# Reordering the sample-state update and the gating and squaring of y on the scalar and vector engines, in the per-group SSD loop

A Trainium2 kernel in raw Bass, reviewed for correctness before it was run.

## The reference

~~~python
import jax
import jax.numpy as jnp
from jax import lax
import numpy as np
D_MODEL = 1024
BATCH = 1
SEQ = 1024
DEPTH = 1
DEC_BATCH = 8
DEC_SEQ = 8
PAST_LEN = 1024
PAGE_SIZE = 128
ATTN_GROUPS = ((128, 1), (512, 4), (2048, 16))
N_ATTN_GROUPS = len(ATTN_GROUPS)
HEADS_PER_GROUP = 8
HEAD_DIM = 64
A_WIDTH = HEADS_PER_GROUP * HEAD_DIM
ATTN_SCALE = HEAD_DIM ** -0.5
SSD_EXPAND = 2
D_INNER = SSD_EXPAND * D_MODEL
SSD_HEAD_DIM = 64
SSD_HEADS = D_INNER // SSD_HEAD_DIM
SSD_GROUPS = 4
SSD_HEADS_PER_GROUP = SSD_HEADS // SSD_GROUPS
SSD_STATE = 128
CONV_W = 4
CONV_DIM = D_INNER + 2 * SSD_GROUPS * SSD_STATE
SSD_CHUNK = 128
D_FF = ((8 * D_MODEL + 3 * 256 - 1) // (3 * 256)) * 256
N_IN = 3 * N_ATTN_GROUPS * A_WIDTH + D_INNER + CONV_DIM + SSD_HEADS + 2 * D_MODEL
RMS_EPS = 1e-6
kernel_name = 'hybrid_dilated_attn_ssd_step'
def rmsnorm(x, w):
    xf = x.astype(jnp.float32)
    y = xf * lax.rsqrt(jnp.mean(xf * xf, axis=-1, keepdims=True) + RMS_EPS)
    return (y * w.astype(jnp.float32)).astype(x.dtype)
def gated_group_rmsnorm(y, z, w):
    g = y.astype(jnp.float32) * jax.nn.silu(z.astype(jnp.float32))
    shp = g.shape
    g = g.reshape(shp[:-1] + (SSD_GROUPS, shp[-1] // SSD_GROUPS))
    g = g * lax.rsqrt(jnp.mean(g * g, axis=-1, keepdims=True) + RMS_EPS)
    return (g.reshape(shp) * w.astype(jnp.float32)).astype(y.dtype)
def split_in(u):
    lead = u.shape[:-1]
    heads = lambda t: t.reshape(lead + (HEADS_PER_GROUP, HEAD_DIM))
    qkv = []
    off = 0
    for _ in range(N_ATTN_GROUPS):
        q = heads(u[..., off:off + A_WIDTH])
        k = heads(u[..., off + A_WIDTH:off + 2 * A_WIDTH])
        v = heads(u[..., off + 2 * A_WIDTH:off + 3 * A_WIDTH])
        qkv.append((q, k, v))
        off += 3 * A_WIDTH
    z = u[..., off:off + D_INNER]
    off += D_INNER
    xbc = u[..., off:off + CONV_DIM]
    off += CONV_DIM
    dt_raw = u[..., off:off + SSD_HEADS]
    off += SSD_HEADS
    gate_raw = u[..., off:off + 2 * D_MODEL]
    return qkv, z, xbc, dt_raw, gate_raw
def masked_softmax_stats(s, valid):
    s = jnp.where(valid, s, -jnp.inf)
    m = jnp.max(s, axis=-1, keepdims=True)
    p = jnp.exp(s - m)
    den = jnp.sum(p, axis=-1, keepdims=True)
    return p / den, (m + jnp.log(den))[..., 0]
def dilated_attn_prompt(q, k, v, window, dil):
    b, l, h, e = q.shape
    band = window // dil
    span = dil * band
    lp = -(-l // span) * span
    nb = lp // span
    def to_blocks(t):
        t = jnp.pad(t, ((0, 0), (0, lp - l), (0, 0), (0, 0)))
        t = t.reshape(b, lp // dil, dil, h, e).transpose(0, 2, 1, 3, 4)
        return t.reshape(b, dil, nb, band, h, e)
    def with_prev(t):
        prev = jnp.pad(t, ((0, 0), (0, 0), (1, 0), (0, 0), (0, 0), (0, 0)))[:, :, :-1]
        return jnp.concatenate([prev, t], axis=3)
    qb = to_blocks(q)
    kk = with_prev(to_blocks(k))
    vv = with_prev(to_blocks(v))
    s = jnp.einsum('brnqhe,brnkhe->brnhqk', qb, kk).astype(jnp.float32) * ATTN_SCALE
    qi = jnp.arange(band)[:, None]
    ki = jnp.arange(2 * band)[None, :]
    dist = qi + band - ki
    band_ok = (dist >= 0) & (dist <= band)
    blk = jnp.arange(nb)[:, None, None]
    valid = band_ok[None] & ((blk > 0) | (ki[None] >= band))
    p, lse = masked_softmax_stats(s, valid[None, None, :, None])
    o = jnp.einsum('brnhqk,brnkhe->brnqhe', p.astype(v.dtype), vv)
    lse = lse.transpose(0, 1, 2, 4, 3)
    def from_blocks(t):
        t = t.reshape((b, dil, lp // dil) + t.shape[4:])
        t = jnp.moveaxis(t, 1, 2).reshape((b, lp) + t.shape[3:])
        return t[:, :l]
    return from_blocks(o), from_blocks(lse)
def dilated_attn_sample(q, kv_all, past_rows, window, dil):
    b, s_len, h, e = q.shape
    nk = window // dil + 1
    idx = past_rows + jnp.arange(s_len)[:, None] - dil * jnp.arange(nk)[None, :]
    valid = idx >= 0
    g = jnp.take(kv_all, jnp.maximum(idx, 0).reshape(-1), axis=1).reshape(b, s_len, nk, 2, h, e)
    s = jnp.einsum('bshe,bskhe->bshk', q, g[:, :, :, 0]).astype(jnp.float32) * ATTN_SCALE
    p, lse = masked_softmax_stats(s, valid[None, :, None, :])
    o = jnp.einsum('bshk,bskhe->bshe', p.astype(q.dtype), g[:, :, :, 1])
    return o, lse
def merge_dilation_groups(outs, lses):
    w = jax.nn.softmax(jnp.stack(lses, axis=0), axis=0)
    o = jnp.einsum('gblh,gblhe->blhe', w, jnp.stack(outs, axis=0).astype(jnp.float32))
    return o.reshape(o.shape[:2] + (A_WIDTH,))
def ssd_chunked(x, dt, a, bm, cm, s0):
    b, l = x.shape[:2]
    q = min(SSD_CHUNK, l)
    lp = -(-l // q) * q
    nc = lp // q
    def chunks(t):
        t = jnp.pad(t.astype(jnp.float32), ((0, 0), (0, lp - l)) + ((0, 0),) * (t.ndim - 2))
        return jnp.moveaxis(t.reshape((b, nc, q) + t.shape[2:]), 1, 0)
    xs = (chunks(x), chunks(dt), chunks(bm), chunks(cm))
    causal = jnp.tril(jnp.ones((q, q), dtype=bool))
    def step(s, inp):
        xc, dtc, bc, cc = inp
        cum = jnp.cumsum(dtc * a, axis=1)
        seg = cum[:, :, None] - cum[:, None, :]
        decay = jnp.exp(jnp.where(causal[None, :, :, None, None], seg, -jnp.inf))
        cb = jnp.einsum('btgn,bsgn->btsg', cc, bc)
        w = cb[..., None] * decay * dtc[:, None]
        y = jnp.einsum('btsgh,bsghp->btghp', w, xc)
        y = y + jnp.einsum('btgn,bghpn->btghp', cc, s) * jnp.exp(cum)[..., None]
        to_end = jnp.exp(cum[:, -1:] - cum) * dtc
        s = jnp.exp(cum[:, -1])[..., None, None] * s + jnp.einsum('bsgh,bsghp,bsgn->bghpn', to_end, xc, bc)
        return s, y
    s_fin, ys = lax.scan(step, s0.astype(jnp.float32), xs)
    y = jnp.moveaxis(ys, 0, 1).reshape((b, lp) + x.shape[2:])[:, :l]
    return y, s_fin
def layer(x, kv_past, conv_prev, ssm_prev, p):
    b, l, _ = x.shape
    h = rmsnorm(x, p['pre_mix_norm'])
    u = h @ p['w_in']
    qkv, z, xbc, dt_raw, gate_raw = split_in(u)
    outs, lses, new_kv = [], [], []
    for gi, (window, dil) in enumerate(ATTN_GROUPS):
        q, k, v = qkv[gi]
        kv_new = jnp.stack([k, v], axis=2)
        if kv_past is None:
            o, lse = dilated_attn_prompt(q, k, v, window, dil)
            keep = min(window, l)
            new_kv.append(kv_new[:, l - keep:])
        else:
            past = kv_past[gi].astype(kv_new.dtype)
            rows = past.shape[1]
            kv_all = jnp.concatenate([past, kv_new], axis=1)
            o, lse = dilated_attn_sample(q, kv_all, rows, window, dil)
            new_kv.append(kv_all[:, kv_all.shape[1] - rows:])
        outs.append(o)
        lses.append(lse)
    a_out = merge_dilation_groups(outs, lses).astype(x.dtype)
    conv_in = jnp.concatenate([conv_prev.astype(x.dtype), xbc], axis=1)
    conv = p['conv_b']
    for i in range(CONV_W):
        conv = conv + conv_in[:, i:i + l] * p['conv_w'][i]
    conv = jax.nn.silu(conv)
    new_conv = conv_in[:, conv_in.shape[1] - (CONV_W - 1):]
    xs = conv[..., :D_INNER].reshape(b, l, SSD_GROUPS, SSD_HEADS_PER_GROUP, SSD_HEAD_DIM)
    bm = conv[..., D_INNER:D_INNER + SSD_GROUPS * SSD_STATE].reshape(b, l, SSD_GROUPS, SSD_STATE)
    cm = conv[..., D_INNER + SSD_GROUPS * SSD_STATE:].reshape(b, l, SSD_GROUPS, SSD_STATE)
    dt = jax.nn.softplus(dt_raw.astype(jnp.float32) + p['dt_bias'].astype(jnp.float32))
    dt = dt.reshape(b, l, SSD_GROUPS, SSD_HEADS_PER_GROUP)
    a = -jnp.exp(p['a_log'].astype(jnp.float32)).reshape(SSD_GROUPS, SSD_HEADS_PER_GROUP)
    s0 = ssm_prev.reshape(b, SSD_GROUPS, SSD_HEADS_PER_GROUP, SSD_HEAD_DIM, SSD_STATE)
    y, s_new = ssd_chunked(xs, dt, a, bm, cm, s0)
    d_skip = p['d_skip'].astype(jnp.float32).reshape(SSD_GROUPS, SSD_HEADS_PER_GROUP)
    y = y + d_skip[:, :, None] * xs.astype(jnp.float32)
    y = gated_group_rmsnorm(y.reshape(b, l, D_INNER).astype(x.dtype), z, p['ssd_norm'])
    a_proj = a_out @ p['w_attn_out']
    b_proj = y @ p['w_ssd_out']
    gate_a = jax.nn.sigmoid(gate_raw[..., :D_MODEL])
    gate_b = jax.nn.sigmoid(gate_raw[..., D_MODEL:])
    mixed = (gate_a * a_proj + gate_b * b_proj) @ p['w_out']
    x = x + rmsnorm(mixed, p['post_mix_norm'])
    h2 = rmsnorm(x, p['pre_ffn_norm'])
    gu = h2 @ p['w_up']
    f = (jax.nn.silu(gu[..., :D_FF]) * gu[..., D_FF:]) @ p['w_down']
    x = x + rmsnorm(f, p['post_ffn_norm'])
    ssm_out = s_new.reshape(b, SSD_HEADS, SSD_HEAD_DIM, SSD_STATE).astype(x.dtype)
    return x, new_kv, new_conv, ssm_out
def setup_inputs(seed: int = 0) -> dict:
    key = jax.random.key(seed)
    ks = jax.random.split(key, 26)
    f32 = jnp.float32
    nrm = lambda k, shape, scale: jax.random.normal(k, shape, f32) * scale
    kv_shape = lambda w: (DEPTH, DEC_BATCH, min(w, PAST_LEN), 2, HEADS_PER_GROUP, HEAD_DIM)
    dt0 = jnp.exp(jax.random.uniform(ks[9], (DEPTH, SSD_HEADS), f32, np.log(1e-3), np.log(1e-1)))
    return {
        'x_prompt': nrm(ks[0], (BATCH, SEQ, D_MODEL), 1.0),
        'x_sample': nrm(ks[1], (DEC_BATCH, DEC_SEQ, D_MODEL), 1.0),
        'cache_kv_w128': nrm(ks[2], kv_shape(ATTN_GROUPS[0][0]), 1.0),
        'cache_kv_w512': nrm(ks[3], kv_shape(ATTN_GROUPS[1][0]), 1.0),
        'cache_kv_w2048': nrm(ks[4], kv_shape(ATTN_GROUPS[2][0]), 1.0),
        'state_conv': nrm(ks[5], (DEPTH, DEC_BATCH, CONV_W - 1, CONV_DIM), 1.0),
        'state_ssm': nrm(ks[6], (DEPTH, DEC_BATCH, SSD_HEADS, SSD_HEAD_DIM, SSD_STATE), 0.5),
        'pre_mix_norm': 1.0 + nrm(ks[7], (DEPTH, D_MODEL), 0.05),
        'w_in': nrm(ks[8], (DEPTH, D_MODEL, N_IN), D_MODEL ** -0.5),
        'conv_w': nrm(ks[10], (DEPTH, CONV_W, CONV_DIM), CONV_W ** -0.5),
        'conv_b': nrm(ks[11], (DEPTH, CONV_DIM), 0.02),
        'dt_bias': dt0 + jnp.log(-jnp.expm1(-dt0)),
        'a_log': jnp.log(jax.random.uniform(ks[12], (DEPTH, SSD_HEADS), f32, 1.0, 16.0)),
        'd_skip': 1.0 + nrm(ks[13], (DEPTH, SSD_HEADS), 0.1),
        'ssd_norm': 1.0 + nrm(ks[14], (DEPTH, D_INNER), 0.05),
        'w_attn_out': nrm(ks[15], (DEPTH, A_WIDTH, D_MODEL), A_WIDTH ** -0.5),
        'w_ssd_out': nrm(ks[16], (DEPTH, D_INNER, D_MODEL), D_INNER ** -0.5),
        'w_out': nrm(ks[17], (DEPTH, D_MODEL, D_MODEL), D_MODEL ** -0.5),
        'post_mix_norm': 1.0 + nrm(ks[18], (DEPTH, D_MODEL), 0.05),
        'pre_ffn_norm': 1.0 + nrm(ks[19], (DEPTH, D_MODEL), 0.05),
        'w_up': nrm(ks[20], (DEPTH, D_MODEL, 2 * D_FF), D_MODEL ** -0.5),
        'w_down': nrm(ks[21], (DEPTH, D_FF, D_MODEL), D_FF ** -0.5),
        'post_ffn_norm': 1.0 + nrm(ks[22], (DEPTH, D_MODEL), 0.05),
    }
def reference(x_prompt, x_sample, cache_kv_w128, cache_kv_w512, cache_kv_w2048, state_conv, state_ssm,
              pre_mix_norm, w_in, conv_w, conv_b, dt_bias, a_log, d_skip, ssd_norm,
              w_attn_out, w_ssd_out, w_out, post_mix_norm, pre_ffn_norm, w_up, w_down, post_ffn_norm):
    yp, ys = x_prompt, x_sample
    pk0, pk1, pk2, pconv, pssm = [], [], [], [], []
    sk0, sk1, sk2, sconv, sssm = [], [], [], [], []
    for li in range(DEPTH):
        p = {
            'pre_mix_norm': pre_mix_norm[li], 'w_in': w_in[li], 'conv_w': conv_w[li], 'conv_b': conv_b[li],
            'dt_bias': dt_bias[li], 'a_log': a_log[li], 'd_skip': d_skip[li], 'ssd_norm': ssd_norm[li],
            'w_attn_out': w_attn_out[li], 'w_ssd_out': w_ssd_out[li], 'w_out': w_out[li],
            'post_mix_norm': post_mix_norm[li], 'pre_ffn_norm': pre_ffn_norm[li], 'w_up': w_up[li],
            'w_down': w_down[li], 'post_ffn_norm': post_ffn_norm[li],
        }
        b_p = yp.shape[0]
        conv0 = jnp.zeros((b_p, CONV_W - 1, CONV_DIM), yp.dtype)
        ssm0 = jnp.zeros((b_p, SSD_HEADS, SSD_HEAD_DIM, SSD_STATE), jnp.float32)
        yp, kvp, cvp, smp = layer(yp, None, conv0, ssm0, p)
        past = (cache_kv_w128[li], cache_kv_w512[li], cache_kv_w2048[li])
        ys, kvs, cvs, sms = layer(ys, past, state_conv[li], state_ssm[li], p)
        pk0.append(kvp[0]); pk1.append(kvp[1]); pk2.append(kvp[2]); pconv.append(cvp); pssm.append(smp)
        sk0.append(kvs[0]); sk1.append(kvs[1]); sk2.append(kvs[2]); sconv.append(cvs); sssm.append(sms)
    kv_w128_prompt = jnp.stack(pk0, axis=0)
    kv_w512_prompt = jnp.stack(pk1, axis=0)
    kv_w2048_prompt = jnp.stack(pk2, axis=0)
    conv_prompt = jnp.stack(pconv, axis=0)
    ssm_prompt = jnp.stack(pssm, axis=0)
    kv_w128_sample = jnp.stack(sk0, axis=0)
    kv_w512_sample = jnp.stack(sk1, axis=0)
    kv_w2048_sample = jnp.stack(sk2, axis=0)
    conv_sample = jnp.stack(sconv, axis=0)
    ssm_sample = jnp.stack(sssm, axis=0)
    return (yp, ys, kv_w128_prompt, kv_w512_prompt, kv_w2048_prompt, conv_prompt, ssm_prompt,
            kv_w128_sample, kv_w512_sample, kv_w2048_sample, conv_sample, ssm_sample)
_drawn_inputs = setup_inputs
def setup_inputs(seed=0):
    import zlib
    import numpy as np
    out = dict(_drawn_inputs(seed))
    spreads = {}
    factors = {}
    for name, (base, spread) in spreads.items():
        noise = np.random.default_rng([zlib.crc32(name.encode()), seed]).standard_normal(out[name].shape)
        drawn = base * np.exp(spread * noise) if base else spread * noise
        out[name] = jnp.asarray(drawn.astype(out[name].dtype))
    for name, factor in factors.items():
        out[name] = (out[name] * factor).astype(out[name].dtype)
    return out
~~~

## The kernel before

This version passed the check below.

Parts that the change does not touch are left out, as marked.

~~~python
from contextlib import ExitStack
import concourse.bass as bass
from concourse import mybir
ACT = mybir.ActivationFunctionType
ALU = mybir.AluOpType
AX = mybir.AxisListType
F32 = mybir.dt.float32
F32R = mybir.dt.float32r
ds = bass.ds
P = 128
D = 1024
KD = D // P
SEQ = 1024
DB, DS = 8, 8
NS = DB * DS
T = SEQ + NS
NT = SEQ // P
PAST = 1024
HEADS, E_ = 8, 64
AW = HEADS * E_
ASC = E_ ** -0.5
GROUPS = ((128, 1), (512, 4), (2048, 16))
ROWS = tuple(min(w, PAST) for w, _ in GROUPS)
NG = len(GROUPS)
NJ = AW // P
DI = 2 * D
SG = 4
SH = 32
HG = SH // SG
NST = 128
XT = DI // SG // P
CONVD = DI + 2 * SG * NST
CT = CONVD // P
CW = 4
FF = 2816
FT = FF // P
# ... lines 37 to 40 left out
EPS = 1e-6
NEG = -1e30
TH = ((0, 384), (384, 736), (736, T))
PW = CW - 1 + SEQ
SW = CW - 1 + DS
CWID = PW + DB * SW
U_SSD = 2
GT = 2
SSD_USES = 2 + 2 * XT + GT + 1 + KD
U_ATT = U_SSD + SG * SSD_USES
NGC = 2 * KD - GT * SG
U_SAM = U_ATT + NJ * NG * 3 + 3
U_PROJ = U_SAM + DB
U_OUT = U_PROJ + KD
U_FF = U_OUT + KD
FF_USES = 4 + KD
U_LAST = U_FF + (FT // 2 - 1) * FF_USES + 4
C_DT = 0
C_SSD = 1
WSSD = ((0, 2), (2, 2), (4, 1), (5, 1), (6, 1), (7, 1))
SSD_CH = 2 + 2 * XT + GT + len(WSSD)
C_ATT = C_SSD + SG * SSD_CH
C_GATE = C_ATT + NJ * NG * 3
C_PROJ = C_GATE + NGC
C_OUT = C_PROJ + KD // 2
C_FF = C_OUT + KD
RAW, SPL = 2, 3
def trunk(nc, x_prompt, x_sample, cache0, cache1, cache2, state_conv, state_ssm, pre_mix_norm, w_in,
# ... lines 69 to 73 left out
    with ctx:
        def scratch(name, shape):
            return nc.dram_tensor(name, shape, F32, kind="Internal").ap()
        def sem(name):
            return ctx.enter_context(nc.semaphore(name))
# ... lines 79 to 161 left out
        epsq = small[:, 104:104 + NT + 1]
        xs = at("xs", [P, XT, T], off=X1)
        zs = at("zs", [P, XT, T], off=X1 + XT * T * 4)
        yH = at("yH", [P, XT, T], F32R, off=X1 + XT * T * 4)
        yL = at("yL", [P, XT, T], F32R, off=X1)
# ... lines 167 to 182 left out
        bm = at("bm", [P, DB // 2, P], off=scan0 + 2 * 4096)
        (cr0, cr1, s0t), _ = region(T0, "ssd", [("cr0", [P, HG, P], F32), ("cr1", [P, HG, P], F32), ("s0t", [P, DB, P], F32)])
        cumrow = [cr0, cr1]
        xbt = at("xbt", [P, XT + 1, P], off=T0 + 3 * T * 4)
# ... lines 187 to 226 left out
        WOR = SPL + 1
# ... lines 228 to 237 left out
        ps = [ctx.enter_context(nc.psum_tensor(f"ps{i}", [P, 512], F32)) for i in range(8)]
        G, A = ps[0:3], ps[3:8]
        TRIO = [(A[0], A[1]), (A[2], A[3]), (G[0], G[1])]
        SEQ_JOBS = [("r", 0)] + [job for i in range(1, NT + 1) for job in (("r", i), ("x", i - 1))] + [("x", NT)]
        SEQ_JOBS.insert(SEQ_JOBS.index(("x", 6)) + 1, ("p", 0))
        JR = [SEQ_JOBS.index(("r", i)) for i in range(NT + 1)]
        JX = [SEQ_JOBS.index(("x", i)) for i in range(NT + 1)]
        JP = SEQ_JOBS.index(("p", 0))
        XG = [0, 1, 1, 2, 2, 2, 3, 3, 3]
        DTB = [A[4], G[2], A[4]]
        OUT_POS = [list(range(KD)), list(range(KD)), [WOR] + [q for q in range(KD) if q != WOR]]
        RING6 = [G[0], G[1], G[2], A[0], A[1], A[2]]
        RING = [G[0], G[1], G[2], A[0]]
        PAIR = [(A[1], A[2]), (A[3], A[4])]
        LAST = [(c, m) for c in range(3) for m in range(KD)]
        TAIL = {**{n: [("x", n)] for n in range(9)}, 9: [("n", 0)], 10: [("f", 0)], 11: [("n", 1)], 12: [("f", 1)], 13: [("n", 2)],
                18: [("f", 2)], 20: [("f", 3)], 22: [("f", 4)], 23: [("f", t) for t in range(5, 9)]}
        TAIL_DVE = (7, 8)
        JOBS = [job for n in range(24) for job in TAIL.get(n, [])]
# ... lines 257 to 336 left out
        el_done, w_done, xe_done, b_ready, d_step = sem("el_done"), sem("w_done"), sem("xe_done"), sem("b_ready"), sem("d_step")
        y_ready, yev_done, cmbm = sem("y_ready"), sem("yev_done"), sem("cmbm")
        s0_in = [sem("s0_in0"), sem("s0_in1")]
        s0_tr, s0t_dve, s0t_act, s0_up, s0_new, ssm_out = sem("s0_tr"), sem("s0t_dve"), sem("s0t_act"), sem("s0_up"), sem("s0_new"), sem("ssm_out")
        st_ready, st_ev, st_out = sem("st_ready"), sem("st_ev"), sem("st_out")
        zs_silu, gate_done, ysq_ready, yH_ready, yL_ready = sem("zs_silu"), sem("gate_done"), sem("ysq_ready"), sem("yH_ready"), sem("yL_ready")
        ysum_done, ysum_smp, yH_smp, acc_step = sem("ysum_done"), sem("ysum_smp"), sem("yH_smp"), sem("acc_step")
        acc_zero, acc_add, ba_out = sem("acc_zero"), sem("acc_add"), sem("ba_out")
        MG = 13
        ZG = [(m, c) for m in range(XT) for c in range(3)]
        NCH = NT + 1
        OUT_ORDER = [(m, c) for m in range(4) for c in range(2)] + [(m, 2) for m in range(4)] + [(m, c) for m in range(4, KD) for c in range(3)]
        COPIES = (((2, 0, 256),), ((2, 256, 256),), ((2, 512, 256),), ((2, 768, 240), (2, 1008, 8)),
                  ((1, 0, 256),), ((1, 256, 240), (1, 496, 8)), ((0, 0, 112), (0, 112, 8)))
        assert all(sum(n for part in COPIES for g, _, n in part if g == gr) == ROWS[gr] - DS for gr in range(NG))
        DSTEPS = [1] + [2] * 8
        DSUM = sum(DSTEPS)
        EL, WD = 2 * NT - 1, NCH + NT - 1
        FILL = {(b, s): n for b in range(DB - 1) for s, n in enumerate((2, 2, 9, 1, 1, 2))}
# ... lines 356 to 609 left out
        def _(pool):
# ... lines 611 to 666 left out
            def spread_xe(g, c):
                pool.wait_ge(a_copied, g * 2 * NCH + 2 * (c + 1))
                pool.tensor_tensor(xe[:, :].rearrange("p (h e) -> p h e", e=64),
                                   xtok[:, :].rearrange("p (h e) -> p h e", e=64),
                                   tokg[:, c, 2, :].unsqueeze(2).to_broadcast([P, HG, 64]), ALU.mult).then_inc(xe_done, 1)
            def pair_rows(g):
                pool.wait_ge(conv_done, g * 6 + 6)
                alone(pool)
                pool.tensor_copy(xbt[:, 0:XT, :].rearrange("p m (s n) -> p m s n", s=2),
                                 xs[:, :, SEQ:T].unsqueeze(2).to_broadcast([P, XT, 2, NS]))
                pool.tensor_copy(xbt[:, XT, :].rearrange("p (s n) -> p s n", s=2),
                                 bc[:, 0, SEQ:T].unsqueeze(1).to_broadcast([P, 2, NS])).then_inc(xe_done, 1)
            def used(k, g):
                return g * SSD_USES + (U_SSD + (k + 1 if k < SG_W else SG_W + 1 + sum(WSSD[k - SG_W])))
            SG_W = 2 + 2 * XT + GT
# ... lines 682 to 793 left out
        def _(act):
            def evac(c, u, pieces):
                act.wait_ge(g_ready[c], u)
                for k, (dst, src) in enumerate(pieces):
                    ins = act.copy(dst, src)
                ins.then_inc(g_free[c], 1)
            def roots(n, u, blocks):
# ... lines 801 to 820 left out
            for i in range(NT + 2):
                if i <= NT:
# ... lines 823 to 828 left out
                    if i < NT:
                        act.wait_ge(xt_ps, JR[i] + 1)
                        act.copy(acc8[:, 4:8, i * P:(i + 1) * P], TRIO[JR[i] % 3][1][:, :].rearrange("p (f n) -> p f n", f=4)).then_inc(xt_act, 1)
                if i >= 1:
                    t = i - 1
                    act.wait_ge(xt_ps, JX[t] + 1)
                    b = TRIO[JX[t] % 3]
                    if t < NT:
                        for h in range(2):
                            ins = act.copy(hH[:, 4 * h:4 * h + 4, t * P:(t + 1) * P], b[h][:, :].rearrange("p (f n) -> p f n", f=4))
                        ins.then_inc(hH_ready, 1)
                    else:
                        act.copy(hH[:, :, SEQ:T], b[0][:, :].rearrange("p (f n) -> p f n", f=KD)).then_inc(hH_ready, 1)
                if i in (5, 8):
                    dt_part((i - 5) // 3)
# ... lines 844 to 876 left out
            def conv_dst(m):
                return bc[:, m, :] if m < 2 else xs[:, m - 2, :]
            with act.Fori(0, SG) as g:
                def conv_silu(m):
# ... lines 881 to 890 left out
                def z_part(k):
                    m, c = ZG[k]
                    evac(c, g * SSD_USES + (U_SSD + 7 + m), [(cols(zs[:, m, :], c), gap(c))])
                def copy_in(c):
                    o, n = chunk(c)
                    act.wait_ge(a_ready, g * NCH + c + 1)
                    if c:
                        act.wait_ge(b_ready, g * NT + c)
                    act.copy(xtok[:, :], A[0][:, :]).then_inc(a_copied, 1)
                    act.copy(bcb[:, 0:P + n], A[1][:, 0:P + n]).then_inc(a_copied, 1)
                def carried(c):
                    act.wait_ge(cr_in[c % 2], g * (80 if c % 2 == 0 else 64) + 16 * (c // 2 + 1))
# ... lines 903 to 905 left out
                def decay(c):
                    o, n = chunk(c)
                    if 1 <= c < NT:
                        carried(c)
                    act.wait_ge(seg_done, g * NCH + c + 1)
                    for h in range(HG):
                        ins = act.activation(dec[c % 2][0:n, h, 0:n], dec[c % 2][0:n, h, 0:n], ACT.Exp, bias=tokg[0:n, c, 0, h:h + 1], scale=1.0)
                    ins.then_inc(exp_done, 1)
                    if c < NT:
                        if c >= 2:
                            act.wait_ge(d_step, g * DSUM + sum(DSTEPS[:c - 1]))
                        act.activation(elg[:, c % 2, :], cumrow[c % 2][:, :, P - 1], ACT.Exp).then_inc(el_done, 1)
                    if c + 2 < NCH:
                        act.wait_ge(el_done, g * EL + 2 * c + 1)
                        load_cumrow(c + 2)
                def load_s0(hp):
                    act.dma_start(s0[hp % 2][:, :, :],
                                  state_ssm[0][:, ds(g * HG + 2 * hp, 2), :, :].rearrange("b h p n -> (h p) b n"))\
                       .then_inc(s0_in[hp % 2], 16)
                for m in range(6):
                    u = g * SSD_USES + (U_SSD + m + 1)
                    cr = craw[m % 2]
                    if m >= 2:
                        act.wait_ge(conv_dve, g * 18 + 3 * (m - 2) + 3)
                    evac(0, u, [(cr[:, 3:3 + TH[0][1]], gap(0))])
                    evac(1, u, [(cr[:, 3 + TH[1][0]:3 + TH[1][1]], gap(1))])
                    evac(2, u, [(cr[:, 3 + TH[2][0]:3 + SEQ], G[2][:, 0:SEQ - TH[2][0]]),
                                (cr[:, PW:CWID].rearrange("p (b i) -> p b i", i=SW)[:, :, CW - 1:],
                                 G[2][:, SEQ - TH[2][0]:T - TH[2][0]].rearrange("p (b i) -> p b i", i=DS))])
                    if m >= 1:
                        conv_silu(m - 1)
                    act.wait_ge(pad_ready, g * 6 + m + 1)
                    act.wait_ge(g_free[2], u)
                    if m >= 1:
                        act.wait_ge(conv_done, g * 6 + m)
                    act.activation(cacc[:, 0:CWID - 3], cr[:, 3:CWID], ACT.Identity,
                                   bias=ccg[:, m, 28:29], scale=ccg[:, m, 27:28]).then_inc(conv_act, 1)
                    if m == 0:
                        act.wait_ge(dt_scr, 16 * 3)
                        load_cumrow(0)
                        load_cumrow(1)
                decay(0)
                conv_silu(5)
                act.dma_start(nc_scr[ds(g + 16, 1), :, :].rearrange("a p n -> p (a n)"), ncg[:, 0, :]).then_inc(nc_out, 16)
                act.dma_start(nc_scr[ds(g + 20, 1), :, :].rearrange("a p n -> p (a n)"), ncg[:, 1, :]).then_inc(nc_out, 16)
                act.dma_start(nc_scr[ds(g * 4, 4), :, :].rearrange("a p n -> p a n"), ncg[:, 2:6, :]).then_inc(nc_out, 16)
                act.wait_ge(conv_done, g * 6 + 6)
                load_s0(1)
                for k in range(3):
                    z_part(k)
                for q in gate_out:
                    act.wait_ge(q, g * 16 * GT + 1)
                copy_in(0)
                decay(1)
                for c in range(NCH):
                    z_part(3 + c)
                    if c + 1 < NCH:
                        copy_in(c + 1)
                    if c == NT - 2:
                        load_s0(0)
                    if c + 2 < NCH:
                        decay(c + 2)
                for c in range(3):
                    act.wait_ge(g_free[c], g * SSD_USES + (U_SSD + 10))
                act.wait_ge(st_ready, g + 1)
                act.copy(st[:, :], A[4][:, :]).then_inc(st_ev, 1)
                for m in range(XT):
                    act.activation(zs[:, m, :], zs[:, m, :], ACT.Silu).then_inc(zs_silu, 1)
                act.wait_ge(st_ev, g + 1)
                act.dma_start(ssm_p[0, 0, ds(g * HG, HG), :, :].rearrange("(a h) p n -> (h p) a n", h=2),
                              st[:, :].rearrange("p (a n) -> p a n", n=P)).then_inc(st_out, 16)
                def y_parts(m):
                    act.wait_ge(gate_done, g * (XT + 1) + m + 1)
                    if m == 0:
                        act.wait_ge(cmbm, g * 3 + 3)
                    if m > 1:
                        act.wait_ge(ysum_done, g * (XT - 1) + m - 1)
                    act.activation((ysq if m else ysum)[:, 0:SEQ], xs[:, m, 0:SEQ], ACT.Square).then_inc(ysq_ready, 1)
                    act.activation(yH[:, m, 0:SEQ], xs[:, m, 0:SEQ], ACT.Copy, scale=sng[:, m:m + 1]).then_inc(yH_ready, 1)
                def gate_part(q, c):
                    w, u = TH[c][1] - TH[c][0], g * SSD_USES + (U_SSD + 11 + q)
                    act.wait_ge(gate_out[c], g * 16 * GT + (16 * q + 1))
                    act.wait_ge(g_ready[c], u)
                    act.activation(gpart[c][:, 0:w], gap(c), ACT.Sigmoid).then_inc(g_free[c], 1)
                    act.wait_ge(g_free[c], u)
                    act.dma_start(gate_scr[q, ds(g, 1), :, TH[c][0]:TH[c][1]].rearrange("a p n -> p (a n)"),
                                  gpart[c][:, 0:w]).then_inc(gate_out[c], 16)
                for hp in range(4):
                    act.wait_ge(s0_tr, g * 4 + hp + 1)
                    act.copy(s0t[:, 4:8, :].rearrange("p b n -> p (b n)"), A[4][:, :]).then_inc(s0t_act, 1)
                    if 1 <= hp < 3:
                        act.wait_ge(ssm_out, g * 64 + 16 * hp)
                        load_s0(hp + 1)
                    if hp == 1:
                        gate_part(0, 1)
                    if hp == 3:
                        gate_part(1, 1)
                    y_parts(hp)
                    if hp == 0:
                        gate_part(0, 0)
                    if hp == 2:
                        gate_part(1, 0)
                    act.wait_ge(s0_new, g * 12 + 3 * hp + 3)
                    act.dma_start(ssm_s[0][:, ds(g * HG + 2 * hp, 2), :, :].rearrange("b h p n -> (h p) b n"),
                                  s0[hp % 2][:, :, :]).then_inc(ssm_out, 16)
                    if hp == 1:
                        gate_part(0, 2)
                    if hp == 3:
                        act.wait_ge(st_out, g * 16 + 16)
                        roots(XT, g * SSD_USES + (U_SSD + 11 + GT), (0, 1))
                        gate_part(1, 2)
                act.wait_ge(ssm_out, g * 64 + 64)
                roots(XT, g * SSD_USES + (U_SSD + 11 + GT), (2,))
            act.wait_ge(acc_add, SG)
            act.dma_start(ba_scr, acc8[:, :, :]).then_inc(ba_out, 16)
            def by_residue(gr, dst, c, hi):
                lo = TH[c][0]
                if gr < 2:
                    return dst[:, lo:hi], G[c][:, 0:hi - lo]
                return (dst.rearrange("p (r a) -> p a r", r=16)[:, lo // 16:hi // 16, :],
                        G[c][:, 0:hi - lo].rearrange("p (a r) -> p a r", r=16))
            def qkv_part(j, gr, i):
                k, c = i // 3, i % 3
                u = j * 9 + (U_ATT + gr * 3 + k + 1)
                dst = qkv[gr][k]
                if c < 2:
                    evac(c, u, [by_residue(gr, dst, c, TH[c][1])])
                else:
                    smp = qkvs[:, k, gr, j, :] if isinstance(j, int) else qkvs[:, k, gr, ds(j, 1), :].rearrange("p a n -> p (a n)")
                    evac(c, u, [by_residue(gr, dst, 2, SEQ),
                                (smp, G[2][:, SEQ - TH[2][0]:T - TH[2][0]])])
            def merge_exp(j):
                act.wait_ge(mg, j * MG + 3)
                act.activation(marg[:, :, :, :], marg[:, :, :, :], ACT.Exp).then_inc(mg_exp, 1)
            def moved_store(n, use, bank):
                y, c = n // 3, n % 3
                k, m = moved_gate(y)
                w = TH[c][1] - TH[c][0]
                act.wait_ge(g_ready[bank], use)
                if n >= 2:
                    act.wait_ge(gate_out[(n - 2) % 3], stores_of(n - 2))
                act.copy(gbuf[n % 2][:, 0:w], G[bank][:, 0:w]).then_inc(g_free[bank], 1)
                act.wait_ge(g_free[bank], use)
                act.dma_start(cols(gate_scr[k, m], c), gbuf[n % 2][:, 0:w]).then_inc(gate_out[c], 16)
            def row_store(q):
                gr, kv = q // 2, q % 2
                act.wait_ge(kvn_ev, 2 * q + 2)
                act.dma_start(kvs[gr][0, :, ROWS[gr] - DS:ROWS[gr], kv].rearrange("b i h e -> b i (h e)"),
                              kvn[q][:, :]).then_inc(kvn_out[q // 4], 16)
            def unit(j, gr, nxt, merge=None, sets=()):
                n = j * 24 + 8 * gr
                for i in range(NT + 1):
                    if i == 1 and merge is not None:
                        merge_exp(merge)
                    if i < NT:
# ... lines 1061 to 1063 left out
                        if i // 2 < len(sets):
                            act.copy(kvn[sets[i // 2]][:, 256 * (i % 2):256 * (i % 2) + 256], A[0][0:NS, 256:512]).then_inc(kvn_ev, 1)
                        kt = k_tile(gr, i)
                        ins = act.copy(vtok[gr][:, i, :], A[0][:, 0:P])
                        if kt is not None:
                            ins = act.copy(ktok[gr][:, kt, :], A[0][:, P:2 * P])
                        ins.then_inc(vt_out, 1)
                        if i // 2 < len(sets) and i % 2:
# ... lines 1072 to 1097 left out
            def keys_in(b, f):
# ... lines 1099 to 1101 left out
                dst = kt_g2[f // 2 - 1][:, :] if f else kt_g0[:, :, :].rearrange("p j n -> p (j n)")
                act.copy(dst, A[f % 3][:, :]).then_inc(kt_act, 1)
            act.wait_ge(unit_out[0], 16 * 3 * NJ + 1)
            act.wait_ge(unit_out[1], 16 * 4 * NJ + 1)
            for b in range(DB):
# ... lines 1107 to 1117 left out
                if b == DB - 1:
                    for i in range(NT):
                        act.wait_ge(mt_ready, i + 1)
                        act.copy(aH[:, :, i * P:(i + 1) * P], G[i % 2][:, :].rearrange("p (j n) -> p j n", j=NJ)).then_inc(aH_ready, 1)
                act.wait_ge(k_fill, 12 * b + 11)
                act.copy(pts[:, 4 * NS:8 * NS].rearrange("p (x d) -> p x d", d=16),
                         A[1][:, :].rearrange("p (x d) -> p x d", d=32)[:, :, 0:16]).then_inc(kt_act, 1)
                gate_fill(b, 3)
# ... lines 1126 to 1131 left out
            act.wait_ge(aS_out, DB)
            act.copy(aH[:, :, SEQ:T], aS[:, :, :]).then_inc(aH_ready, 1)
            def sigmoids(c):
                act.wait_ge(gates_in, 16 * (6, 8, 10)[c])
                for k in range(2):
                    act.activation(gates[c][k][:, SG:KD, :], gates[c][k][:, SG:KD, :], ACT.Sigmoid).then_inc(gate_sig, 1)
            def mixed_high(c):
                for f in range(KD):
                    act.wait_ge(mix_step, 3 * (c * KD + f + 1))
                    act.copy(cols(mH[:, f, :], c), cols(accm[:, f, :], c)).then_inc(hH_ready, 1)
            def out_evict(c, m):
                n, w = c * KD + m, TH[c][1] - TH[c][0]
                src = RING6[n % 6][:, 0:w]
                act.wait_ge(g_ready[c], U_OUT + m + 1)
                act.copy(cols(m2[:, OUT_POS[c][m], :], c), src)
                if m == 0:
                    dst = sE[c % 2]
# ... lines 1149 to 1174 left out
            def ff_high(t):
# ... lines 1176 to 1178 left out
                if t == 0:
                    act.wait_ge(w_split, C_FF + 1)
                act.copy(wH[seq % SPL][:, :], wraw[seq % RAW][:, :]).then_inc(w_hi, 1)
            for c in range(3):
                sigmoids(c)
# ... lines 1184 to 1220 left out
            def hidden(k, u, first=False):
                par = k_par(k)
                for i in range(2):
# ... lines 1224 to 1226 left out
                    for c in range(3):
                        act.wait_ge(g_free[c], u + 2 * i + 2)
                    act.copy(uH[par][:, i, :], sq[i][:, :]).then_inc(uH_ready, 1)
            k_even = [True]
            def k_par(k):
# ... lines 1232 to 1237 left out
            for k, (kind, t) in enumerate(JOBS):
# ... lines 1239 to 1241 left out
                if kind == "x":
                    act.copy(yt[0:r, t, 0:512], b0[0:r, :])
                    act.copy(yt[0:r, t, 512:D], b1[0:r, :]).then_inc(job_act, 1)
                elif kind == "n":
                    act.copy(ncrow[:, D * t:D * t + 512], b0[0:27, :])
                    act.copy(ncrow[:, D * t + 512:D * t + D], b1[0:27, :]).then_inc(job_act, 1)
                    if t == 2:
                        act.wait_ge(job_act, k + 1)
# ... lines 1250 to 1264 left out
        def _(dve):
# ... lines 1266 to 1344 left out
            with dve.Fori(0, SG) as g:
# ... lines 1346 to 1379 left out
                def weigh(c):
                    o, n = chunk(c)
                    dve.wait_ge(exp_done, g * NCH + c + 1)
                    dve.wait_ge(a_copied, g * 2 * NCH + 2 * c + 2)
                    dve.tensor_tensor(dec[c % 2][0:n, :, 0:n], dec[c % 2][0:n, :, 0:n],
                                      bcb[0:n, P:P + n].unsqueeze(1).to_broadcast([n, HG, n]), ALU.mult).then_inc(w_done, 1)
# ... lines 1386 to 1390 left out
                    return a.rearrange("p (h e) -> p h e", e=64)
                def combine(c):
                    o, n = chunk(c)
                    b = g * DSUM + sum(DSTEPS[:c])
                    if c == NT:
                        dve.tensor_tensor(heads(ytok[0:n, :]), heads(A[3][0:n, :]),
                                          tokg[0:n, c, 3, :].unsqueeze(2).to_broadcast([n, HG, 64]), ALU.mult).then_inc(d_step, 1)
                        dve.wait_ge(d_step, b + 1)
                        dve.tensor_tensor(ytok[0:n, :], ytok[0:n, :], A[2][0:n, :], ALU.add).then_inc(d_step, 1)
                        return
                    dve.wait_ge(b_ready, g * NT + c + 1)
                    if c == 0:
                        dve.tensor_copy(st[:, :], A[4][:, :]).then_inc(d_step, 1)
                        return
                    dve.wait_ge(el_done, g * EL + 2 * c + 1)
                    dve.tensor_tensor(heads(st[:, :]), heads(st[:, :]),
                                      elg[:, c % 2, :].unsqueeze(2).to_broadcast([P, HG, 64]), ALU.mult).then_inc(d_step, 1)
                    dve.wait_ge(d_step, b + 1)
                    dve.tensor_tensor(st[:, :], st[:, :], A[4][:, :], ALU.add).then_inc(d_step, 1)
                def add_skip(c):
                    o, n = chunk(c)
                    if c == NT:
                        dve.wait_ge(y_ready, g + 1)
                    else:
                        dve.wait_ge(b_ready, g * NT + c + 1)
                    y = A[0] if c == NT else A[2 + c % 2]
                    for m in range(XT):
                        ins = dve.scalar_tensor_tensor(out=xs[:, m, o:o + n], in0=xs[:, m, o:o + n],
                                                       scalar=ecd[:, m, DB:DB + 1], in1=y[:, m * n:(m + 1) * n],
                                                       op0=ALU.mult, op1=ALU.add)
                    ins.then_inc(yev_done, 1)
                dve.wait_ge(conv_done, g * 6 + 6)
                seg(1)
                weigh(0)
                for c in range(NT):
                    if c + 1 < NT:
                        weigh_c(c + 1)
                    combine(c)
                    weigh(c + 1)
                    if c + 2 < NCH:
                        seg(c + 2)
                    if c == NT - 1:
                        dve.memset(cm[:, :], 0.0).then_inc(cmbm, 1)
                        dve.tensor_tensor(bm[:, :, :], bcb[:, 0:P].unsqueeze(1).to_broadcast([P, DB // 2, P]),
                                          bsel[:, :].unsqueeze(2).to_broadcast([P, DB // 2, P]), ALU.mult).then_inc(cmbm, 1)
                        dve.wait_ge(cmbm, g * 3 + 1)
                        dve.tensor_copy(cm[:, :].rearrange("p (b i) -> p b i", i=40)[:, :, 0:DS],
                                        bc[:, 1, SEQ:T].rearrange("p (b i) -> p b i", i=DS)).then_inc(cmbm, 1)
                    add_skip(c)
                for hp in range(4):
                    s = s0[hp % 2]
                    dve.wait_ge(s0_tr, g * 4 + hp + 1)
                    dve.tensor_copy(s0t[:, 0:4, :].rearrange("p b n -> p (b n)"), A[1][:, :]).then_inc(s0t_dve, 1)
                    if hp == 0:
                        dve.wait_ge(yev_done, g * NCH + NT)
                    dve.wait_ge(zs_silu, g * XT + hp + 1)
                    dve.tensor_tensor(xs[:, hp, 0:SEQ], xs[:, hp, 0:SEQ], zs[:, hp, 0:SEQ], ALU.mult).then_inc(gate_done, 1)
                    for b in range(DB):
                        ins = dve.tensor_scalar(s[:, b, :], s[:, b, :], ecd[:, hp, b:b + 1], None, ALU.mult)
                    ins.then_inc(s0_new, 1)
                    dve.wait_ge(s0_new, g * 12 + 3 * hp + 1)
                    dve.wait_ge(s0_up, g * 4 + hp + 1)
                    if hp == 3:
                        combine(NT)
                    for i in range(2):
                        dve.tensor_tensor(s[:, 4 * i:4 * i + 4, :].rearrange("p b n -> p (b n)"),
                                          s[:, 4 * i:4 * i + 4, :].rearrange("p b n -> p (b n)"),
                                          A[1 + 3 * i][:, :], ALU.add).then_inc(s0_new, 1)
                    dve.wait_ge(yH_ready, g * XT + hp + 1)
                    dve.scalar_tensor_tensor(out=yL[:, hp, 0:SEQ], in0=xs[:, hp, 0:SEQ], scalar=sng[:, hp:hp + 1],
                                             in1=yH[:, hp, 0:SEQ].bitcast(F32), op0=ALU.mult, op1=ALU.subtract).then_inc(yL_ready, 1)
                def scale(c):
                    dve.wait_ge(g_free[c], g * SSD_USES + (U_SSD + 11 + GT))
                    dve.reciprocal(cols(rs, c), cols(rs, c)).then_inc(rs_ready, 1)
                    dve.wait_ge(rs_ready, g * 3 + (NT + 2 + c))
                def scaled(k):
                    m, c = OUT_ORDER[k]
                    w = TH[c][1] - TH[c][0]
                    if m == 0 and c < 2:
                        scale(c)
                    if (m, c) == (3, 1):
                        scale(2)
                    dve.wait_ge(g_ready[c], g * SSD_USES + (U_SSD + 12 + GT + m))
                    if k >= 3:
                        dve.wait_ge(acc_step, g * 3 * KD + k - 2)
                    else:
                        dve.wait_ge(gate_out[k], g * 16 * GT + (16 * GT + 1))
                    dve.tensor_tensor(sprod[k % 3][:, 0:w], ybank(m, c), cols(rs, c), ALU.mult).then_inc(g_free[c], 1)
                def accumulate(k):
                    m, c = OUT_ORDER[k]
                    w = TH[c][1] - TH[c][0]
                    dve.wait_ge(g_free[c], g * SSD_USES + (U_SSD + 12 + GT + m))
                    dve.tensor_tensor(cols(acc8[:, m, :], c), cols(acc8[:, m, :], c), sprod[k % 3][:, 0:w], ALU.add).then_inc(acc_step, 1)
                dve.wait_ge(acc_zero, 1)
                scaled(0)
                scaled(1)
                accumulate(0)
                scaled(2)
                add_skip(NT)
                accumulate(1)
                dve.wait_ge(yev_done, g * NCH + NCH)
                dve.tensor_tensor(xs[:, :, SEQ:T], xs[:, :, SEQ:T], zs[:, :, SEQ:T], ALU.mult).then_inc(gate_done, 1)
                dve.wait_ge(gate_done, g * (XT + 1) + XT + 1)
                dve.wait_ge(ysum_done, g * (XT - 1) + XT - 1)
                scaled(3)
                accumulate(2)
                sq4 = ysq[:, 0:XT * NS].rearrange("p (m n) -> p m n", n=NS)
                dve.tensor_tensor(sq4, xs[:, :, SEQ:T], xs[:, :, SEQ:T], ALU.mult).then_inc(ysum_smp, 1)
                for m in range(XT):
                    dve.tensor_scalar(yH[:, m, SEQ:T], xs[:, m, SEQ:T], sng[:, m:m + 1], None, ALU.mult).then_inc(yH_smp, 1)
                scaled(4)
                accumulate(3)
                dve.wait_ge(ysum_smp, g * 2 + 1)
                dve.tensor_reduce(ysum[:, SEQ:T], sq4.rearrange("p m n -> p n m"), AX.X, ALU.add).then_inc(ysum_smp, 1)
                dve.wait_ge(yH_smp, g * XT + XT)
                for m in range(XT):
                    ins = dve.scalar_tensor_tensor(out=yL[:, m, SEQ:T], in0=xs[:, m, SEQ:T], scalar=sng[:, m:m + 1],
                                                   in1=yH[:, m, SEQ:T].bitcast(F32), op0=ALU.mult, op1=ALU.subtract)
                ins.then_inc(yL_ready, 1)
# ... lines 1510 to 1515 left out
            UNIT_STEPS = {0: (1, 3), 2: (4, 6), 3: (7, 8), 4: (9, 9), 5: (10, 10), 6: (11, 11), 7: (12, 12), 8: (13, 13)}
# ... lines 1517 to 1828 left out
        def _(pe):
# ... lines 1830 to 1935 left out
            def group(g, nxt):
# ... lines 1937 to 1952 left out
                def by_token(c):
# ... lines 1954 to 1956 left out
                    if c == NT:
                        pe.wait_ge(xe_done, g * (NCH + 1) + 1)
                        alone(pe)
                    for m in range(XT):
                        pe.transpose(A[0][:, m * P:(m + 1) * P], xs[:, m, o:o + n] if c < NT else xbt[:, m, :], ident[:, :])
                    pe.transpose(A[1][:, 0:P], bc[:, 0, o:o + n] if c < NT else xbt[:, XT, :], ident[:, :])
                    pe.matmul(A[1][0:n, P:P + n], bc[:, 0, o:o + n], bc[:, 1, o:o + n], start=True, stop=True)\
                      .then_inc(a_ready, 1)
                def scan(c):
                    o, n = chunk(c)
                    pe.wait_ge(w_done, g * WD + (WD if c == NT else 2 * c + 1))
                    pe.wait_ge(xe_done, g * (NCH + 1) + c + 2)
                    if c >= 2:
                        pe.wait_ge(yev_done, g * NCH + c - 1)
                    if c == NT:
                        alone(pe)
# ... lines 1973 to 1995 left out
                by_token(0)
                for c in range(NCH):
                    z_part(3 + c)
                    if c == NT:
# ... lines 2000 to 2003 left out
                    scan(c)
                    if c + 1 < NCH:
                        by_token(c + 1)
                def y_sums(c):
# ... lines 2008 to 2019 left out
                pe.wait_ge(st_ev, g + 1)
                pe.wait_ge(a_copied, g * 2 * NCH + 2 * NCH)
                for hp in range(4):
                    pe.wait_ge(s0_in[hp % 2], g * 32 + 16 * (hp // 2) + 16)
                    if hp:
                        pe.wait_ge(s0_new, g * 12 + 3 * hp)
                    for b in range(DB):
                        mm = pe.transpose(A[1 + 3 * (b // 4)][:, (b % 4) * P:(b % 4 + 1) * P], s0[hp % 2][:, b, :], ident[:, :])
                    mm.then_inc(s0_tr, 1)
                    gate_half(3 * hp)
                    pe.wait_ge(s0t_dve, g * 4 + hp + 1)
                    pe.wait_ge(s0t_act, g * 4 + hp + 1)
                    if hp == 0:
                        pe.wait_ge(cmbm, g * 3 + 3)
                        pe.wait_ge(yev_done, g * NCH + NT)
                    for b in range(4):
                        for i in range(2):
                            pe.matmul(A[3][32 * i:32 * i + 32, hp * P:(hp + 1) * P], cm[:, 160 * i + 32 * b:160 * i + 32 * b + 32],
                                      s0t[:, 4 * i + b, :], start=b == 0, stop=b == 3)
                    for i in range(2):
                        rows = slice(NS * i, NS * i + NS)
# ... lines 2041 to 2383 left out
_INS = ['x_prompt', 'x_sample', 'cache_kv_w128', 'cache_kv_w512', 'cache_kv_w2048', 'state_conv', 'state_ssm',
        'pre_mix_norm', 'w_in', 'conv_w', 'conv_b', 'dt_bias', 'a_log', 'd_skip', 'ssd_norm', 'w_attn_out',
        'w_ssd_out', 'w_out', 'post_mix_norm', 'pre_ffn_norm', 'w_up', 'w_down', 'post_ffn_norm']
_OUTS = ([(1, SEQ, D), (DB, DS, D)] + [(1, 1, min(w, SEQ), 2, HEADS, E_) for w, _ in GROUPS]
         + [(1, 1, CW - 1, CONVD), (1, 1, SH, 64, NST)] + [(1, DB, r, 2, HEADS, E_) for r in ROWS]
         + [(1, DB, CW - 1, CONVD), (1, DB, SH, 64, NST)])
def kernel(**inputs):
# ... lines 2391 to 2396 left out
    for name in _INS:
        a = _np.ascontiguousarray(inputs[name])
        arrays[f"in_{name}_dram"] = a
        args.append(nc.dram_tensor(f"in_{name}_dram", a.shape, _mybir.dt.from_np(a.dtype), kind="ExternalInput").ap())
    for i, shape in enumerate(_OUTS):
        args.append(nc.dram_tensor(f"out_{i}_dram", shape, _mybir.dt.float32, kind="ExternalOutput").ap())
# ... lines 2403 to 2406 left out
~~~

## The change

The change shortens the chain through the four sample-state steps of each SSD group. The scalar engine copies the first transposed half state right after one SiLU instead of after four, so the tensor engine can start its state matmuls sooner. The gating product for block `hp + 1` and its square and high part move to the end of step `hp`. They then fill time in which the next step's transposes run, rather than standing in front of the state update.

~~~diff
--- before.py
+++ after.py
@@ -968,10 +968,17 @@
                 for c in range(3):
                     act.wait_ge(g_free[c], g * SSD_USES + (U_SSD + 10))
                 act.wait_ge(st_ready, g + 1)
                 act.copy(st[:, :], A[4][:, :]).then_inc(st_ev, 1)
-                for m in range(XT):
+                def state_rows(hp):
+                    act.wait_ge(s0_tr, g * 4 + hp + 1)
+                    act.copy(s0t[:, 4:8, :].rearrange("p b n -> p (b n)"), A[4][:, :]).then_inc(s0t_act, 1)
+                def z_silu(m):
                     act.activation(zs[:, m, :], zs[:, m, :], ACT.Silu).then_inc(zs_silu, 1)
+                z_silu(0)
+                state_rows(0)
+                for m in range(1, XT):
+                    z_silu(m)
                 act.wait_ge(st_ev, g + 1)
                 act.dma_start(ssm_p[0, 0, ds(g * HG, HG), :, :].rearrange("(a h) p n -> (h p) a n", h=2),
                               st[:, :].rearrange("p (a n) -> p a n", n=P)).then_inc(st_out, 16)
                 def y_parts(m):
@@ -990,25 +997,27 @@
                     act.wait_ge(g_free[c], u)
                     act.dma_start(gate_scr[q, ds(g, 1), :, TH[c][0]:TH[c][1]].rearrange("a p n -> p (a n)"),
                                   gpart[c][:, 0:w]).then_inc(gate_out[c], 16)
                 for hp in range(4):
-                    act.wait_ge(s0_tr, g * 4 + hp + 1)
-                    act.copy(s0t[:, 4:8, :].rearrange("p b n -> p (b n)"), A[4][:, :]).then_inc(s0t_act, 1)
+                    if hp:
+                        state_rows(hp)
                     if 1 <= hp < 3:
                         act.wait_ge(ssm_out, g * 64 + 16 * hp)
                         load_s0(hp + 1)
                     if hp == 1:
                         gate_part(0, 1)
                     if hp == 3:
                         gate_part(1, 1)
-                    y_parts(hp)
                     if hp == 0:
+                        y_parts(0)
                         gate_part(0, 0)
                     if hp == 2:
                         gate_part(1, 0)
                     act.wait_ge(s0_new, g * 12 + 3 * hp + 3)
                     act.dma_start(ssm_s[0][:, ds(g * HG + 2 * hp, 2), :, :].rearrange("b h p n -> (h p) b n"),
                                   s0[hp % 2][:, :, :]).then_inc(ssm_out, 16)
+                    if hp < 3:
+                        y_parts(hp + 1)
                     if hp == 1:
                         gate_part(0, 2)
                     if hp == 3:
                         act.wait_ge(st_out, g * 16 + 16)
@@ -1436,16 +1445,19 @@
                         dve.wait_ge(cmbm, g * 3 + 1)
                         dve.tensor_copy(cm[:, :].rearrange("p (b i) -> p b i", i=40)[:, :, 0:DS],
                                         bc[:, 1, SEQ:T].rearrange("p (b i) -> p b i", i=DS)).then_inc(cmbm, 1)
                     add_skip(c)
+                def gated(m):
+                    if m == 0:
+                        dve.wait_ge(yev_done, g * NCH + NT)
+                    dve.wait_ge(zs_silu, g * XT + m + 1)
+                    dve.tensor_tensor(xs[:, m, 0:SEQ], xs[:, m, 0:SEQ], zs[:, m, 0:SEQ], ALU.mult).then_inc(gate_done, 1)
                 for hp in range(4):
                     s = s0[hp % 2]
                     dve.wait_ge(s0_tr, g * 4 + hp + 1)
                     dve.tensor_copy(s0t[:, 0:4, :].rearrange("p b n -> p (b n)"), A[1][:, :]).then_inc(s0t_dve, 1)
                     if hp == 0:
-                        dve.wait_ge(yev_done, g * NCH + NT)
-                    dve.wait_ge(zs_silu, g * XT + hp + 1)
-                    dve.tensor_tensor(xs[:, hp, 0:SEQ], xs[:, hp, 0:SEQ], zs[:, hp, 0:SEQ], ALU.mult).then_inc(gate_done, 1)
+                        gated(0)
                     for b in range(DB):
                         ins = dve.tensor_scalar(s[:, b, :], s[:, b, :], ecd[:, hp, b:b + 1], None, ALU.mult)
                     ins.then_inc(s0_new, 1)
                     dve.wait_ge(s0_new, g * 12 + 3 * hp + 1)
@@ -1455,8 +1467,10 @@
                     for i in range(2):
                         dve.tensor_tensor(s[:, 4 * i:4 * i + 4, :].rearrange("p b n -> p (b n)"),
                                           s[:, 4 * i:4 * i + 4, :].rearrange("p b n -> p (b n)"),
                                           A[1 + 3 * i][:, :], ALU.add).then_inc(s0_new, 1)
+                    if hp < 3:
+                        gated(hp + 1)
                     dve.wait_ge(yH_ready, g * XT + hp + 1)
                     dve.scalar_tensor_tensor(out=yL[:, hp, 0:SEQ], in0=xs[:, hp, 0:SEQ], scalar=sng[:, hp:hp + 1],
                                              in1=yH[:, hp, 0:SEQ].bitcast(F32), op0=ALU.mult, op1=ALU.subtract).then_inc(yL_ready, 1)
                 def scale(c):
~~~

## The check

The check is the build for the chip, then a run in the instruction-level simulator with its race detector on. The run must end, and the outputs must be finite and agree with the reference within bounds. The ways it can end:

A. it passes
B. a data race: two accesses to the same memory (SBUF, PSUM or DRAM) that nothing orders, a PSUM bank conflict among them
C. a semaphore race: a wait that different increments can meet, or an increment or clear that is not ordered with a wait and can change what the wait sees
D. deadlock or hang: instructions wait on each other for ever, whether the build finds the cycle, the simulator stops, or the run times out
E. NaN or inf turns up in an output or on the way
F. wrong values: finite, but they differ from the reference by more than the check allows
G. a read of memory that was never written or still holds another tile's data, or an access out of bounds
H. the build refuses the kernel: no space, an operand or instruction that the hardware rules do not allow, or a check of the builder such as low-precision accumulation
I. the chip stops the program with an error

## The review, before the run

**Increment counts per trip of `g`.**
- `zs_silu` still gets 4, one from `z_silu(0)` and three from the loop.
- `s0t_act` gets 4: `state_rows(0)` early, then `if hp: state_rows(hp)`.
- `gate_done` gets 4 from `gated` plus 1 from the sample product, which matches `g * (XT + 1)`.
- `ysq_ready` and `yH_ready` get 4 each from `y_parts(0)` and three calls of `y_parts(hp + 1)`.
- `s0_new` stays at 12.
- Each of these semaphores keeps its one visible incrementing engine and its order, so no wait can be met by a different increment.

**PSUM A[4] and A[1].** The tensor engine transposes into them only after `pe.wait_ge(st_ev, g + 1)` and the full `a_copied` count. The early `state_rows(0)` follows the `st` copy and waits for `s0_tr`. The update matmuls wait for `s0t_dve` and `s0t_act`, and the next transposes wait for `s0_new` 3·hp. The Trainium skill's PSUM page makes any two engines in one bank and quadrant a collision. The two evacuations use different banks, and each hand-over has a semaphore.

**s0t.** The three SiLUs that used to precede `state_rows(0)` carried no waits, and the `st_ev` wait that also preceded it is covered by `s0_tr`, which the tensor engine raises only after its own `st_ev` wait, so no ordering is lost. Later rewrites follow `s0_tr`, which the tensor engine signals after its reads of the previous step.

**xs/yL and zs/yH aliasing.** `yH[m]` covers `zs[m]` and is written after `gate_done` m+1. `yL[m]` covers `xs[m]` and is written after `yH_ready` m+1, which follows both scalar-engine reads. `gated(hp + 1)` touches only block hp+1, while the following `yL` touches block hp. The `yev_done` wait in `gated(0)` covers all four blocks, because `add_skip` increments after its last block. `gated(1)` needs `zs_silu` 2, and no later SiLU depends on it.

**ysq and ysum.** Block 0 goes to `ysum`, still behind the `cmbm` wait and still before `gate_part(0, 0)`. Blocks 2 and 3 wait for `ysum_done` 1 and 2 before overwriting `ysq`. Block 1 loses the earlier `s0_tr` 2 and `ssm_out` 16 as predecessors. It keeps `gate_done` 2 and `s0_new` 3. Work that those lost waits covered includes the tail of tensor step 0, the transposes of step 1 and the store of `s0[0]`. A buffer still live through later steps would already have raced with the old schedule.

**s0 ring.** `load_s0(hp + 1)` keeps its `ssm_out` wait, and each store keeps its `s0_new` wait.

**Circular waits, step by step.**
- Step 0: `y_parts(1)` needs `gate_done` 2. The vector engine reaches `gated(1)` after `s0_up` 1, which needs only `state_rows(0)` from the scalar engine. Its next wait, `yH_ready` 1, was met by `y_parts(0)`.
- Step 1: `y_parts(2)` needs `gate_done` 3 and `ysum_done` 1. The latter needs square 1, already issued. `gate_part(0, 2)` now stands behind it, but no visible tensor work of step 1 needs that evacuation.
- Step 2: `y_parts(3)` needs `gate_done` 4 and `ysum_done` 2. Square 2 was issued in step 1.

**Least trusted place.** The new `y_parts(3)` stands before `state_rows(3)`, so `ysum_done` 2 must not need tensor step 3. The sum is evidently made by the pool engine, whose program there is not shown. With `SPL = 3`, chunk 14's weight split would probably wait for gate tile 1 (chunk 11), which apparently finishes in step 3. If the pool placed that split before its second sum, the loop would close and hang. Chunk 13 would wait only for gate tile 0, apparently finished in step 1. The natural order makes the sums before chunk 14, since its split cannot start until near the end of the state steps. The old code already rules out that split before the first sum. This is an inference, not a quoted line.

**Numerics, shapes, legality.** Every operand, dtype and arithmetic expression is unchanged; only positions move. Sample columns of `xs` and `zs` are handled by the untouched tail.

Chances: A 81%, B 6%, C 2%, D 8%, E 0.5%, F 1%, G 0.5%, H 1%, I 0%.

Forecast: A

## The result

The version passed the check. It also gave the right result on a Trainium2 chip.

## Which parts matter

Each of these was run through the same check:

- the change without its part at lines 1445 to 1459 (from `dve.wait_ge(yev_done, g * NCH + NT)`) of the kernel before: passed the check

## Why

The change moves work and adds none, so the points to check are whether every wait still has its increment ahead of it and whether every buffer keeps a guard.

**Counts.** The likeliest slip was a doubled `state_rows(0)`. The guard `if hp:` keeps `s0t_act` at 4 per trip of `g`. Without it, step 0 would raise the semaphore twice. The tensor engine's step 1 wait, `pe.wait_ge(s0t_act, g * 4 + hp + 1)` with value 2, could then be met by a copy of step 0's state. In the same way `if hp < 3:` keeps `gated` and `y_parts` at four calls each. A fifth call, with `hp + 1` = 4, would index `xs[:, 4, ...]`, outside its `XT` = 4 blocks.

**Circular waits.** The scalar engine's order in step `hp` is `state_rows(hp)`, then the load, then the store, then `y_parts(hp + 1)`. The vector engine reaches `gated(hp + 1)` only after `dve.wait_ge(s0_up, g * 4 + hp + 1)`. The tensor work before that signal needs `state_rows(hp)`, which stands earlier in the scalar program than the wait for `gate_done` `hp + 2`. Had `y_parts(hp + 1)` been placed before `state_rows(hp)`, the scalar engine would have waited on a gating that needs its own later copy, and the kernel would hang.

The vector engine's `dve.wait_ge(yH_ready, g * XT + hp + 1)` asks for block `hp`. That block comes from `y_parts(hp)`, issued at the end of the previous scalar step (for block 0, inside step 0). It does not ask for block `hp + 1`.

**The run with the vector part left out.** With lines 1445 to 1459 as before, gating of block `hp + 1` again follows `s0_tr` of step `hp + 1`, while the scalar engine still runs `y_parts(hp + 1)` at the end of step `hp`. This passed. By the code, `gate_done` 3 then needs the transposes of step 2, which need `load_s0(2)`. That load is issued in scalar step 1 ahead of `y_parts(2)`, and `load_s0(3)` stands likewise in step 2 ahead of `y_parts(3)`. In that variant, a load placed after `y_parts` would have closed a loop. So the scalar order passed the check with either vector order. The vector move alone, with the old scalar order, was not run.

**Aliased buffers.** `yL` lies on `xs` and `yH` on `zs`. `gated(hp + 1)` touches block `hp + 1` only, and the `yL` that follows touches block `hp`. In the prompt columns `yH[m]` overwrites `zs[m]` only behind `act.wait_ge(gate_done, g * (XT + 1) + m + 1)`. Dropping the wait `dve.wait_ge(zs_silu, g * XT + m + 1)` would let a gating read `zs` before its SiLU.

**ysq.** Blocks 2 and 3 still wait for `ysum_done`. Block 1 can start earlier than before, still behind `gate_done` 2 and `s0_new` 3.

**PSUM and s0t.** The early copy of `A[4]` still waits for `s0_tr`, and the tensor engine writes `A[4]` again only after `s0t_act`.

**Not settled.** The passes show that `ysum_done` 2 does not depend on the part of tensor step 3 that stands behind its `s0t_act` wait, since `y_parts(3)` stands before `state_rows(3)` in both runs. The transposes of step 3 need no `state_rows(3)`, so the passes say nothing of them. They do not show why, because the lines that raise `ysum_done` are not printed. Nor do they show which other buffers share memory with `ysq` and `ysum`, or whether the reordering saves time.

## On a chip

This version also gave the right result on a Trainium2 chip, so what the simulator left open did not show in that result. The Trainium skill's page on PSUM says the hardware does not arbitrate two engines in one bank and quadrant, and that colliding reads can be wrong near the edge of the overlap even without an error. Here the hand-overs of `A[1]` and `A[4]` visible in the code each go through a semaphore, so they do not lean on timing.

## The review in hindsight

The forecast was right. The step that decided it was the walk through the circular waits, where the scalar wait on `gate_done` 2 was traced back through `s0_up` 1 to `state_rows(0)`, which stands earlier in the scalar program. For steps 1 and 2 the review named `gate_done` 3 and 4 without writing out the same trace.

The counts of `zs_silu`, `s0t_act` and `gate_done` were also worked out rather than assumed.

The place named as least trusted, `ysum_done` 2 before `state_rows(3)`, was a fair doubt. The review marked its closing argument as an inference. Both passing runs contain that order, so no such dependency closes a loop in them, though the reasoning about the pool engine's weight splits stays unconfirmed.

One thin spot is the `ysq` paragraph. It names two predecessors that block 1 loses, leaves out the waits of `gate_part(0, 1)`, which stood before `y_parts(1)` in the old order, and then argues that a longer-lived buffer would already have raced, but it does not say which accesses in the newly opened window were excluded. No printed line closes that, because the offsets of `ysq` and `ysum` are in lines left out.

## What to carry to other kernels

When work is moved forward across steps on several engines, list for each moved wait which instruction raises it, and check that whatever that instruction needs from the waiting engine stands earlier in that engine's own program. Then recount the increments per trip, since a peeled first step and a dropped last step are places where a count can go off by one. If two engines are reordered together, also check each one against the other's old order: here the scalar order held with either vector order, as the run with the vector part left out showed.
